# A change to a kernel

A Trainium2 kernel in raw Bass. Each change is traced through the code before it is run; then its result is given, and at the end why.

## The inputs

From the reference program:

~~~python
D_MODEL = 1024
BATCH = 1
SEQ = 256
DEPTH = 2
CTX_LEN = 256
GRID_W = 64
HEAD_DIM = D_MODEL // 16
N_FOURIER_GROUPS = 4
N_NA_HEADS = 4
N_GLA_HEADS = 4
N_GQA_HEADS = 4
N_GQA_KV_HEADS = 2
GQA_GROUP = N_GQA_HEADS // N_GQA_KV_HEADS
GLA_DK = HEAD_DIM // 2
GLA_DV = HEAD_DIM
GLA_GATE_RANK = 16
GLA_TAU = 16.0
GLA_CHUNK = 64
NA_ROWS = 8
NA_COLS = 16
Q_BLOCK = 128
D_FF = 256 * ((8 * D_MODEL // 3 + 255) // 256)
ROPE_THETA = 10000.0
EPS = 1e-6
N_MOD = 9
W_FOURIER = N_FOURIER_GROUPS * HEAD_DIM
W_NA = N_NA_HEADS * HEAD_DIM
W_GLA = N_GLA_HEADS * GLA_DV
W_GQA = N_GQA_HEADS * HEAD_DIM
D_MIX = W_FOURIER + W_NA + W_GLA + W_GQA
D_IN = sum(w for _, w in IN_LAYOUT)
N_META = 16
MIX_WIDTH = D_MODEL
FOX_WIDTH = MIX_WIDTH // 2
RET_WIDTH = MIX_WIDTH - FOX_WIDTH
FOX_HEAD_DIM = 64
FOX_HEADS = FOX_WIDTH // FOX_HEAD_DIM
RET_HEADS = 4
RET_HEAD_DIM = RET_WIDTH // RET_HEADS
D_FF_2 = -(-8 * D_MODEL // (3 * 256)) * 256
BLOCK_Q = 128
RET_CHUNK = 128
def setup_inputs(seed=0):
    out = dict(first_inputs(seed))
    for name, value in second_inputs(seed + 1).items():
        if name != "x":
            out[name + "_2"] = value
    return out
def setup_inputs(seed=0):
    import zlib
    import numpy as np
    out = dict(_drawn_inputs(seed))
    spreads = {}
    factors = {'na_q_norm': 8.0,
     'na_k_norm': 8.0,
     'na_rpb': 8.0,
     'gla_b_gate_f': 7.765,
     'gla_b_gate_b': 7.277,
     'gqa_q_norm': 8.0,
     'gqa_k_norm': 8.0,
     'ret_gn_2': 4.833,
     'ffn_norm_2': 2.835,
     'final_norm_2': 2.667}
    for name, (base, spread) in spreads.items():
        noise = np.random.default_rng([zlib.crc32(name.encode()), seed]).standard_normal(out[name].shape)
        drawn = base * np.exp(spread * noise) if base else spread * noise
        out[name] = jnp.asarray(drawn.astype(out[name].dtype))
    for name, factor in factors.items():
        out[name] = (out[name] * factor).astype(out[name].dtype)
    return out
~~~

## The kernel

This version passes the check below. Parts that the changes do not touch are left out, as marked.

~~~python
import math
from contextlib import ExitStack
import numpy as np
import concourse.bass as bass
import concourse.mybir as mybir
F32 = mybir.dt.float32
F32R = mybir.dt.float32r
I32 = mybir.dt.int32
ALU = mybir.AluOpType
ACT = mybir.ActivationFunctionType
AX = mybir.AxisListType
P = 128
D = 1024
KC = D // P
SEQ = 256
NX, NZ = 256, 256
N1 = NX + NZ
META = 16
N2 = META + SEQ
DEPTH = 2
FF = 2816
FC = FF // P
NMOD = 9
EPS = 1e-6
HD = 64
RING = 3
MOD_RING = 3
# ... lines 28 to 35 stand in the diff
NV1 = 640
PROJ1 = [("T", NAK, P, True), ("T", NAQ, P, False), ("T", GATE, 32, True), ("T", GLAK, P, True),
         ("T", NAK + 1, P, True), ("V", NAV, P, True), ("T", NAQ + 1, P, False), ("T", GLAQ, P, False),
# ... lines 39 to 47 left out
FQ, FK, RQ, RK, RG = 0, 4, 8, 12, 16
NSLOT2 = 24
FLOG = -1
# ... lines 51 to 64 left out
S_L1 = {"naq": 0, "nak": 1, "gqaq": 2, "gqak": 3, "gla": 4, "bf": 5, "bb": 6, "bmod": 7}
SW1 = 7 + NMOD * KC
S_L2 = {"attn": 0, "ffn": KC, "gn": 2 * KC, "bfg": 2 * KC + 4}
# ... lines 68 to 75 stand in the diff
C_DFTL = C_DFTD + 2 * P
DFT = C_DFTL + 2 * 2 * SEQ
C_ONES128, C_PERM128 = 0, P
# ... lines 79 to 84 left out
LEVELS = 7
def constants():
    c = np.zeros((P, CONSTS), np.float64)
# ... lines 88 to 93 stand in the diff
    c[:, C_IDENT:C_IDENT + P] = np.eye(P)
    for t, at, n in ((c, C_PERM64, HD), (d, C_PERM128, P)):
        for i in range(P):
# ... lines 97 to 106 left out
    norm = 1.0 / math.sqrt(SEQ * HD)
# ... lines 108 to 116 left out
    c[:, C_COS1:C_COS1 + SEQ] = np.tile(np.cos(ang), (4, 1))
# ... lines 118 to 141 left out
    def __init__(self, table=None, banks=None):
# ... lines 143 to 145 left out
        self.table, self.banks, self.count = {}, {}, {}
# ... lines 147 to 152 left out
def build(nc, A, old=None):
    ev = Events(*(old or (None, None)))
    ctx = ExitStack()
    with ctx:
# ... lines 157 to 164 left out
        def sem(name):
            return ctx.enter_context(nc.semaphore(name))
        def made(name, *key, by=1, frees=None, unit=None):
            if name not in ev.sems:
                ev.sems[name] = sem(name)
            ev.count[name] = ev.count.get(name, 0) + by
            ev.table[(name, *key)] = (name, ev.count[name])
            if frees is not None:
                ev.table[("free",) + frees] = (name, ev.count[name])
            if unit is not None:
                ev.table[("unit_used", unit)] = (name, ev.count[name])
            return ev.sems[name], by
        def when(name, *key):
            if ev.counting:
                return high_parts, 1
            family, value = ev.known[(name, *key)]
            if family not in ev.sems:
                ev.sems[family] = sem(family)
            return ev.sems[family], value
        def bank(*key):
            return psum[ev.bank_known.get(key, 0)]
        resid = sb("resid", KC * (META + N1)).rearrange("p (c n) -> p c n", c=KC)
        const = sb("const", CONSTS)
# ... lines 188 to 203 left out
        arena = sb("arena", 15488)
# ... lines 205 to 207 left out
        parts2 = sb("mixed_parts2", NSLOT2 * N2, F32R, over=place_of["arena"]).rearrange("p (c n) -> p c n", c=NSLOT2)
        proj2 = arena[:, 0:NSLOT2 * N2].rearrange("p (c n) -> p c n", c=NSLOT2)
        v2 = arena[:, NSLOT2 * N2:NSLOT2 * N2 + 3 * NV2].rearrange("p (t n) -> p t n", t=3)
        probs_t = arena[:, 9728:11904].rearrange("p (e k n) -> p e k n", e=2, k=4)
        probs = arena[:, 11904:13952].rearrange("p (b e n) -> p b e n", b=2, e=2)
        bias = arena[:, 13952:15488]
# ... lines 214 to 221 stand in the diff
        gates = mod_flat[:, 0:1024].rearrange("p (g n) -> p g n", g=2)
        decay = mod_flat[:, 1024:3072].rearrange("p (b g n) -> p b g n", b=2, g=2)
        decay_x = mod_flat[:, 1024:3072].rearrange("p (b g n) -> p b g n", b=4, g=2)
        cross = mod_flat[:, 1024:3072].rearrange("p (h t n) -> p h t n", h=4, t=4)
        c_cols = sb("c_cols", 2 * KC).rearrange("p (c s) -> p c s", c=KC)
# ... lines 227 to 232 left out
        mod_raw = sb("mod_raw", DEPTH * 2 * NMOD * KC).rearrange("p (l s n) -> p l s n", l=DEPTH, s=2)
        mod = sb("mod", DEPTH * 2 * NMOD * KC).rearrange("p (l s n) -> p l s n", l=DEPTH, s=2)
        dft = sb("dft", DFT)
        masks = sb("masks", LEVELS * P, I32).rearrange("p (v n) -> p v n", v=LEVELS)
        wgate = sb("wgate", DEPTH * 2 * P).rearrange("p (l n) -> p l n", l=DEPTH)
        squares = sb("squares", 2 * N1).rearrange("p (b n) -> p b n", b=2)
# ... lines 239 to 244 stand in the diff
        early_r = sb("early_parts", 2 * KC * (NX + 2), F32R, over=place_of["arena"] + 11264 * 4).rearrange(
            "p (k c n) -> p k c n", k=2, c=KC)
        stat = sb("softmax_stats", 4 * 8).rearrange("p (b e n) -> p b e n", b=2, e=2)
        one_hot = sb("one_hot", 8, F32R)
        assert top[0] <= nc.sbuf_usable_end, (top[0], nc.sbuf_usable_end)
        psum = [ctx.enter_context(nc.psum_tensor(f"bank{i}", [P, 512], F32))[:, :] for i in range(8)]
# ... lines 251 to 257 left out
        def cst(at, n=P, rows=P):
            return const[0:rows, at:at + n]
        def cst2(at, n=P, rows=P):
            return const2[0:rows, at:at + n]
        def scalar1(l, name, j=0):
            at = l * SW1 + S_L1[name] + j
            return small[:, at:at + 1]
# ... lines 265 to 267 left out
        unit_loaded = [sem(f"unit_loaded{i}") for i in range(RING)]
# ... lines 269 to 272 left out
        def after(tag):
            both = [(0, NX, 0, NX), (NX, N1, NX, N1)]
            second = [(0, N2, 0, N2)]
            name, l = tag[0], tag[-1]
# ... lines 277 to 283 stand in the diff
                return [5, 6, 7], both, META, ("ffn2", l), (l, 6)
            if name == "out1":
                return [], [(0, NX, 0, NX)], META, ("ffn2", l), (l, 6)
            if name == "ffn2" and l == 0:
                return [6, 7], both, META, ("ffn1", 1), (1, 0)
# ... lines 289 to 308 left out
        def mix_parts(l):
            hi, lo = x_parts(N1)
# ... lines 311 to 320 left out
        def norm_cols(tag, g):
            groups = after(tag)[1]
            return (groups[0][2], groups[-1][3]) if g == "all" else groups[g][2:]
        def parts_for(to):
            if to == ("ffn2", 1):
                return early_r[:, 0], early_r[:, 1]
            return x_parts(N2 if to[0] in ("b2", "ffn") else N1)
# ... lines 328 to 336 left out
        def first_pairs(l):
            out = []
            hi, lo = mix_parts(l)
            tm = ("mix1", l)
            for kind, q, k, c, vcol, at, ready in (
# ... lines 342 to 346 left out
                both = dict(c=c, ready=ready, v_ready=("v_placed", tm, VUNIT1[vcol]), mix=(("out1", l), at))
# ... lines 348 to 350 left out
                if l == 0:
                    out.append(dict(id=(kind + "z", l, c), q=proj1[:, q, NX:N1], k=proj1[:, k, NX:N1],
                                    tiles=[(0, P, 2 * NZ)], kind="twin", cols=(0, NZ),
                                    v=[(*v[t][0:2], t - 2, 0, NZ) for t in (2, 3)],
                                    hi=hi[at][:, NX:N1], lo=lo[at][:, NX:N1], last=True, **both))
# ... lines 356 to 362 left out
        def fox_pairs(l):
# ... lines 364 to 369 left out
            for c in range(4):
                out.append(dict(id=("fox", l, c), q=proj2[:, FQ + c, :], k=proj2[:, FK + c, :], tiles=tiles,
# ... lines 372 to 375 left out
                                hi=parts2[:, FQ + c, first:N2], lo=parts2[:, FK + c, first:N2],
# ... lines 377 to 404 left out
        block = ctx.enter_context(nc.Block())
        @block.sync
# ... lines 407 to 418 stand in the diff
                for s in range(RING):
                    sp.wait_ge(low_parts, turn * RING + (s + 1 - RING))
                    sp.dma_start(ring[:, s], A["stream"][turn * RING + s]).then_inc(unit_loaded[s], 16)
            for u in range(turns * RING, UNITS):
                sp.wait_ge(low_parts, u - RING + 1)
                sp.dma_start(ring[:, u % RING], A["stream"][u]).then_inc(unit_loaded[u % RING], 16)
            for g in range(2):
                sp.wait_ge(*when("final_norm", (g + 1) * KC // 2 - 1))
                cols = slice(g * KC * NX // 2, (g + 1) * KC * NX // 2)
                sp.dma_start(A["out"][:, cols], xf[:, cols]).then_inc(*made("out_stored", g, by=16))
# ... lines 429 to 438 stand in the diff
                loaded[0] = max(loaded[0], upto)
            def norm(tag):
                _, _, _, to, how = after(tag)
                if to in SCALED_LATE:
                    return
                hi, lo = parts_for(to)
                for g in groups_of(tag):
                    a, b = norm_cols(tag, g)
                    for c in range(1, KC, 2):
                        pool.wait_ge(*when("x_high" if isinstance(how[1], str) else "shifted", to, c, g))
                        pool.tensor_tensor(lo[:, c, a:b], scaled[:, c, a:b], hi[:, c, a:b].bitcast(F32),
                                           ALU.subtract).then_inc(*made("x_low_pool", to, c, g))
                        ev.table[("x_low", to, c, g)] = ev.table[("x_low_pool", to, c, g)]
            def hidden_low(tag, n, parts, l=None):
                hi, lo = hidden_parts(n, parts)
                nf = FC // parts
                for h in range(parts):
                    for f in range(nf):
                        pool.wait_ge(*when("hidden_high", tag, h, f))
                        pool.tensor_tensor(lo[:, f], fresh[:, f % 2, 0:n], hi[:, f].bitcast(F32),
                                           ALU.subtract).then_inc(*made("hidden_low", tag, h, f))
# ... lines 460 to 464 left out
            def gla_exponents(l, v, n):
# ... lines 466 to 476 left out
                pool.tensor_tensor(dq[:, :, 0, :], cv[:, :, 0, :], c_mid, ALU.subtract).then_inc(
                    *made("exponents", l, v, 0))
                pool.tensor_tensor(dq[:, :, 1, :], bv[:, :, 1, :], b_mid, ALU.subtract).then_inc(
                    *made("exponents", l, v, 1))
                pool.tensor_tensor(dk[:, :, 0, :], b_mid, bv[:, :, 0, :], ALU.subtract).then_inc(
                    *made("exponents", l, v, 2))
                pool.tensor_tensor(dk[:, :, 1, :], c_mid, cv[:, :, 1, :], ALU.subtract).then_inc(
                    *made("exponents", l, v, 3))
            def gla_decayed(l, v, n):
                pool.wait_ge(*when("decays", l, v))
                pool.tensor_tensor(decays(l, v), decays(l, v), proj1[:, GLAQ:GLAK + 1, 0:n], ALU.mult).then_inc(
                    *made("decayed", l, v))
            def gla_levels(l):
# ... lines 490 to 494 left out
                gla_exponents(l, 1, n)
                for v in range(LEVELS + 1):
# ... lines 497 to 507 stand in the diff
            c_loads(0)
            mod_loads(2 * KC + MOD_RING)
            pool.dma_start(masks, A["masks"].rearrange("p (v n) -> p v n", v=LEVELS)).then_inc(
                *made("masks_loaded", 0, by=16))
# ... lines 512 to 518 stand in the diff
                norm(("ffn1", l))
                gla_levels(l)
                pool.wait_ge(*when("gla_out", l, 1 - l, 1))
# ... lines 522 to 524 left out
                else:
                    pool.dma_start(const2, A["consts2"]).then_inc(*made("consts2_loaded", 0, by=16))
                norm(("out1", l))
                if l == 0:
                    pool.wait_ge(*when("win_max", "nax", 0, 1, 1, 1))
                    pool.dma_start(bias, A["na_bias"][1]).then_inc(*made("bias_loaded", 1, by=16))
                hidden_low(("ffn2", l), n, 2 - l, 1 if l == 0 else None)
                norm(("ffn2", l))
            for l in range(DEPTH):
# ... lines 534 to 536 left out
                if l + 1 < DEPTH:
                    norm(("ffn", l))
        @block.tensor
        def _(pe):
            taken = [0]
            bank_user = {}
# ... lines 543 to 548 stand in the diff
                ev.banks[key] = b
                return psum[b]
            unit = [0]
            def weights():
                u = unit[0]
                unit[0] += 1
                pe.wait_ge(low_parts, u + 1)
                return [w[:, u % RING].rearrange("p (b n) -> p b n", b=8) for w in (high, low)]
            def product(out, w, b, xh, xl, start, stop):
                pe.matmul(out, w[0][:, b], xh, start=start, stop=False)
                pe.matmul(out, w[0][:, b], xl, start=False, stop=False)
                return pe.matmul(out, w[1][:, b], xh, start=False, stop=stop)
            def mean_square(tag, g):
                a, b = norm_cols(tag, g)
                pe.wait_ge(*when("sumsq", *sum_key(tag, KC - 1, g)))
                pe.matmul(take("mean", tag, g)[:, 0:b - a], cst(C_ONESD), sumsq[:, a:b], start=True,
                          stop=True).then_inc(*made("mean", tag, g))
            def first_units(tag, keys, n, xh, xl, order, prev=None):
                ps = [take(*key) for key in keys]
                ws = [weights() for key in keys[:2]]
                first = unit[0] - 2
                groups = list(groups_of(prev)) if prev else [None]
                for g in groups:
                    a, b = norm_cols(prev, g) if len(groups) > 1 else (0, n)
                    def part(i, c):
                        mm = product(ps[i][:, a:b], ws[i], c, chunk(xh, c)[:, a:b], chunk(xl, c)[:, a:b],
                                     c == order[0], c == order[-1])
                        if c == order[-1] and g == groups[-1]:
                            mm.then_inc(*made(*keys[i], unit=first + i))
                    for c in order:
                        pe.wait_ge(*when("x_low", tag, c, *([] if g is None else [g])))
                        for i in range(2):
                            part(i, c)
                        if g == 0 and c == 2 and after(prev)[0]:
                            mean_square(prev, 1)
                        if g == 0 and c == 3 and late_scale(prev):
                            mean_square(prev, 0)
                    if len(keys) > 2:
                        if g == groups[0]:
# ... lines 588 to 593 stand in the diff
                late, groups, *_ = after(tag)
                if not late:
                    if not late_scale(tag):
                        mean_square(tag, 0)
# ... lines 598 to 600 left out
                for g, (a, b, _, _) in enumerate(groups):
                    for d in late:
                        p = take("down", tag, h, d, g)
                        for i in range(nb):
# ... lines 605 to 612 left out
                            if i == nb - 1:
                                mm.then_inc(*made("down", tag, h, d, g, unit=used))
                            elif used is not None:
                                mm.then_inc(*made("unit_read", used, unit=used))
# ... lines 617 to 619 left out
                assert len(held) <= RING
            def ffn(tag, n, parts, prev):
                xh, xl = parts_for(tag)
                hh, hl = hidden_parts(n, parts)
                cols = SCALED_LATE.get(tag, n)
# ... lines 625 to 630 stand in the diff
                            continue
                        for what in ("gate", "up")[h == 0 and f == 1 and begun(prev) > 2:]:
                            p = take(what, tag, h, f)
                            w = weights()
# ... lines 635 to 637 left out
                            mm.then_inc(*made(what, tag, h, f, unit=unit[0] - 1))
                    j = 0
                    for d in range(first_late(tag) if h == parts - 1 else KC):
                        p = take("down", tag, h, d)
                        for f in range(nf):
# ... lines 643 to 648 left out
                            if f < nf - 1 and j % 8 == 0:
                                mm.then_inc(*made("unit_read", unit[0] - 1, unit=unit[0] - 1))
                        mm.then_inc(*made("down", tag, h, d, unit=unit[0] - 1 if j % 8 == 0 else None))
                    if h == parts - 1:
                        late_products(tag, h, nf, w, hh, hl, range(nf))
            def project(tag, plan, i, nx, n, src, vtemp, vtiles, prev=None, halfway=None):
                xh, xl = x_parts(nx)
# ... lines 656 to 710 left out
            def scores(pr, j):
# ... lines 712 to 715 left out
                ps = [take("scores", *pr["id"], j, e) for e in range(2)]
# ... lines 717 to 731 left out
            def turn(pr, j):
                _, nq, nk = pr["tiles"][j]
# ... lines 734 to 907 left out
            def ret_stat(l, what, h):
# ... lines 909 to 911 left out
                else:
                    pe.wait_ge(*when("ret_squares", l, h))
# ... lines 914 to 939 stand in the diff
                ffn(t1, N1, 2, ("ffn2", 0) if l else ("start",))
                mixing(l, t1)
# ... lines 942 to 944 left out
            for l in range(DEPTH):
# ... lines 946 to 948 left out
                hi, lo = fox_parts()
# ... lines 950 to 953 left out
        def _(act):
            split = [0, 0]
            def split_ahead(used):
                split[1] += used
                while split[0] < min(split[1] + RING, UNITS):
                    u = split[0]
                    split[0] += 1
                    if u >= RING:
                        act.wait_ge(*when("unit_used", u - RING))
                    act.wait_ge(unit_loaded[u % RING], 16 * (u // RING + 1))
                    act.activation(high[:, u % RING], ring[:, u % RING], ACT.Copy).then_inc(high_parts, 1)
            def ln_exp():
                act.preload_act_table_set(LN_EXP)
# ... lines 967 to 971 left out
            def square(tag, d, g, *ready):
                if ready:
                    act.wait_ge(*when(*ready))
                base = after(tag)[2]
                a, b = norm_cols(tag, g)
                out = sumsq[:, a:b] if d == 0 else squares[:, d % 2, a:b]
                if d >= 3:
                    act.wait_ge(*when("sumsq", *sum_key(tag, d - 2, g)))
                act.activation(out, resid[:, d, base + a:base + b], ACT.Square).then_inc(
                    *made("resid_squares", tag, d, g))
# ... lines 982 to 990 left out
            def norm(tag, g, chunks):
                _, _, _, to, (l, m) = after(tag)
                hi, _ = parts_for(to)
                a, b = norm_cols(tag, g)
                s = stream_of(tag, g)
                for c in chunks:
                    act.wait_ge(*when("scaled", to, c, g))
                    if isinstance(m, str):
                        act.activation(hi[:, c, a:b], scaled[:, c, a:b], ACT.Copy).then_inc(*made("x_high", to, c, g))
                        continue
                    shift = mod[:, l, s, m * KC + c:m * KC + c + 1]
                    act.wait_ge(*when("mod", l, m))
                    act.activation(hi[:, c, a:b], scaled[:, c, a:b], ACT.Identity, bias=shift).then_inc(
                        *made("x_high", to, c, g))
                    if c % 2:
                        act.activation(scaled[:, c, a:b], scaled[:, c, a:b], ACT.Identity, bias=shift).then_inc(
                            *made("shifted", to, c, g))
            def early_high(tag, d):
                _, _, base, to, how = after(tag)
                hi, _ = parts_for(to)
# ... lines 1011 to 1016 left out
            def late_chunks(tag, h):
                late, _, _, to, _ = after(tag)
# ... lines 1019 to 1036 left out
            def ffn(tag, n, parts):
                hh, _ = hidden_parts(n, parts)
# ... lines 1039 to 1191 left out
            def mixing(l):
# ... lines 1193 to 1195 left out
                for k in range(MIX_STEPS):
# ... lines 1197 to 1243 left out
                    if k == len(PROJ1) + 1:
                        hi, _ = x_parts(N1)
# ... lines 1246 to 1265 left out
            def second_mixing(l):
                tp = ("b2", l)
                tiles = fox_tiles(l)
                for k in range(FOX_STEPS):
# ... lines 1270 to 1287 left out
                    if k == 2:
# ... lines 1289 to 1291 left out
                        act.activation(negc[0:8, 1, :], negc[0:8, 1, :], ACT.Ln, bias=eps_one[0:8, 1:2]).then_inc(
# ... lines 1293 to 1303 left out
            def ret_root(l, h):
                act.wait_ge(*when("ret_var", l, h))
                p = bank("ret_var", l, h)
# ... lines 1307 to 1325 stand in the diff
            for l in range(DEPTH):
                t1, tm, to, t2 = ("ffn1", l), ("mix1", l), ("out1", l), ("ffn2", l)
                n = N1 if l == 0 else NX
# ... lines 1329 to 1359 left out
        def _(dve):
            split = [0, 0]
            def split_ahead(used):
                split[1] += used
                while split[0] < min(split[1] + RING, UNITS):
                    u = split[0]
                    split[0] += 1
                    dve.wait_ge(high_parts, u + 1)
                    dve.tensor_tensor(low[:, u % RING], ring[:, u % RING], high_f[:, u % RING],
                                      ALU.subtract).then_inc(low_parts, 1)
            def mod_dot(l, j):
                n = l * NMOD * KC + j
                streams = 1 if (l == 1 and j >= 5 * KC) else 2
                dve.wait_ge(*when(f"mod_loaded{n % MOD_RING}", n))
                for s in range(streams):
# ... lines 1375 to 1377 left out
                    dots[s] = ("mod_dot", n) if s == streams - 1 else ("mod_dot_x", n)
                    dve.tensor_tensor_reduce(junk[:, s], mod_ring[:, n % MOD_RING], csilu[:, s], 1.0, 0.0,
                                             ALU.mult, ALU.add, mod_raw[:, l, s, j:j + 1]).then_inc(*made(*dots[s]))
                if j % KC == KC - 1:
                    mod_finish(l, j // KC, streams)
# ... lines 1383 to 1392 stand in the diff
                dve.scalar_tensor_tensor(mod[:, l, 0:streams, cols], mod_raw[:, l, 0:streams, cols], add, b,
                                         ALU.add, ALU.add).then_inc(*made("mod_sum", l, m))
                dve.wait_ge(*when("mod_sum", l, m))
                half = 0.5 if m in (2, 8) else 1.0
                dve.tensor_scalar(mod[:, l, 0:streams, cols], mod[:, l, 0:streams, cols], half, None,
                                  ALU.mult).then_inc(*made("mod", l, m))
            def sum_squares(tag, d, g):
                a, b = norm_cols(tag, g)
                dve.wait_ge(*when("resid_squares", tag, d, g))
                if d == 0:
                    return
                if d >= 2:
                    dve.wait_ge(*when("sumsq", *sum_key(tag, d - 1, g)))
                dve.tensor_tensor(sumsq[:, a:b], sumsq[:, a:b], squares[:, d % 2, a:b], ALU.add).then_inc(
                    *made("sumsq", tag, d, g))
                if g == "all" and d == KC - 1:
                    for k in range(2):
                        ev.table[("sumsq", tag, d, k)] = ev.table[("sumsq", tag, d, g)]
            def low_part(tag, out, c, n, whole):
                dve.wait_ge(*when("x_high", tag, c))
                dve.tensor_tensor(out[1][:, c, 0:n], whole, out[0][:, c, 0:n].bitcast(F32),
                                  ALU.subtract).then_inc(*made("x_low_dve", tag, c))
                ev.table[("x_low", tag, c)] = ev.table[("x_low_dve", tag, c)]
            def norm(tag, g, chunks):
                _, _, base, to, (l, m) = after(tag)
                hi, lo = parts_for(to)
                a, b = norm_cols(tag, g)
                s = stream_of(tag, g)
                gain = isinstance(m, str)
                if not gain:
                    dve.wait_ge(*when("mod", l, m + 1))
                dve.wait_ge(*when("rstd", (tag, g)))
                for c in chunks:
                    scale = scalar2(l, m, c) if gain else mod[:, l, s, (m + 1) * KC + c:(m + 1) * KC + c + 1]
                    dve.scalar_tensor_tensor(scaled[:, c, a:b], resid[:, c, base + a:base + b], scale,
                                             rstd[:, 0, a:b], ALU.mult, ALU.mult).then_inc(*made("scaled", to, c, g))
                    if c % 2:
                        e = c - 1
                        dve.wait_ge(*when("x_high", to, e, g))
                        high_e = hi[:, e, a:b].bitcast(F32)
                        if gain:
                            last = dve.tensor_tensor(lo[:, e, a:b], scaled[:, e, a:b], high_e, ALU.subtract)
                        else:
                            last = dve.scalar_tensor_tensor(lo[:, e, a:b], scaled[:, e, a:b],
                                                            mod[:, l, s, m * KC + e:m * KC + e + 1], high_e,
                                                            ALU.add, ALU.subtract)
                        last.then_inc(*made("x_low_dve", to, e, g))
                        ev.table[("x_low", to, e, g)] = ev.table[("x_low_dve", to, e, g)]
# ... lines 1441 to 1486 left out
            def early_low(tag, d):
                _, _, base, to, how = after(tag)
                hi, lo = parts_for(to)
# ... lines 1490 to 1500 left out
            def residual(tag, l, m, streams, h, nb, last_part, dots_of=None):
                late, groups, base, to, _ = after(tag)
# ... lines 1503 to 1507 left out
                def add(d, parts, *g):
# ... lines 1509 to 1683 left out
                dve.tensor_tensor(pr["lo"], bank("attended", *pr["id"])[:, pr["cols"][0]:pr["cols"][1]],
                                  pr["hi"].bitcast(F32),
                                  ALU.subtract).then_inc(*made("mixed_low", *pr["id"], frees=("attended", *pr["id"])))
# ... lines 1687 to 1730 left out
            def mixing(l):
# ... lines 1732 to 1735 left out
                for k in range(MIX_STEPS):
# ... lines 1737 to 1787 left out
                    if k == len(PROJ1) + 1:
                        hi, lo = x_parts(N1)
# ... lines 1790 to 1863 left out
            def second_mixing(l):
                tp = ("b2", l)
                tiles = fox_tiles(l)
                for k in range(FOX_STEPS):
# ... lines 1868 to 1885 left out
                    for h in ret_done_at(k - 1):
                        ret_low(l, h)
                    if k in tiles:
# ... lines 1889 to 1918 stand in the diff
                streams = BOTH if l == 0 else ONLY_X
                for h in ffn(t1, N1, 2, 0 if l == 0 else None):
                    residual(t1, l, 2, BOTH, h, FC // 2, h == 1, 0 if l == 0 else None)
                mixing(l)
                for c in range(2):
# ... lines 1924 to 1926 left out
                    dve.tensor_tensor(x, x, proj1[:, GLAR + c, 0:n], ALU.mult).then_inc(*made("mix_gla", l, c))
# ... lines 1928 to 1939 left out
            dve.wait_ge(*when("rstd", (("ffn", 1), 0)))
# ... lines 1941 to 1951 left out
def ffn_units(w1, w3, w2, halves):
    up = np.stack([blocks(w1), blocks(w3)], 1)
# ... lines 1954 to 1966 left out
def kernel(**inputs):
# ... lines 1968 to 1979 left out
        for name, part in order:
# ... lines 1981 to 1984 left out
    for l in range(DEPTH):
        w = a["w_in_2"][l]
        start = {FQ: 0, FK: 512, RQ: 1544, RK: 2056, RG: 3080}
        for kind, dst, width in PROJ2:
            if kind == "V":
                lo = 1024 + dst if dst < 512 else 2568 + dst - 512
            else:
                lo = 1536 if dst == FLOG else start[dst - dst % 4] + dst % 4 * P
# ... lines 1993 to 2015 left out
    for half in range(2):
        for j in range(6):
            rows = a["na_rpb"][:, :, j - 2 - half + 7]
            got = rows[:, :, col]
            na_bias[:, half, :, :, j] = np.where(inside[None, None], got, np.float32(NEG)).transpose(0, 2, 1, 3)
    na_bias = na_bias.reshape(DEPTH, P, 4 * 6 * 64)
    kept, dft, second = constants()
    tr = lambda v: v.T.reshape(KC, P, -1).transpose(1, 0, 2)
# ... lines 2024 to 2031 stand in the diff
        "small": np.concatenate(small, 1), "consts": kept, "dft": dft, "consts2": second, "masks": level_masks(),
        "wgate": wgate, "na_bias": na_bias,
    }
    arrays = {k: np.ascontiguousarray(v) for k, v in arrays.items()}
    def program(old):
        nc = bacc.Bacc("TRN2", target_bir_lowering=False, num_devices=1)
        A = {k: nc.dram_tensor(f"{k}_dram", v.shape, mybir.dt.from_np(v.dtype), kind="ExternalInput").ap()
             for k, v in arrays.items()}
        A["out"] = nc.dram_tensor("out_dram", (P, KC * NX), F32, kind="ExternalOutput").ap()
        return nc, build(nc, A, old)
    _, counted = program(None)
    nc, _ = program((counted.table, counted.banks))
# ... lines 2044 to 2046 left out
~~~

## The check

Each version is built for the chip and then run in the instruction-level simulator with its race detector on. The run must end, and the outputs must be finite and agree with the reference within bounds. A version can fail by a data race, a semaphore race, a deadlock, NaN or inf, wrong values, a read of memory that it has not written, or a refusal by the build. The simulator fills memory that was never written with NaN and refuses most reads of bytes that still belong to an earlier tile. The race detector takes semaphore waits and drains, with what follows from them, as order. Queue order serves between TensorE's matmuls and transposes, except in the row-tile case below; on another engine it does not order a compute instruction's write after an earlier compute instruction's read, whatever the distance. It also counts as data races, when nothing orders them, two engines on one PSUM bank and 32-partition quadrant, reads included; two matmuls from different row tiles of one tiling mode into one bank and quadrant; and two Pool instructions in which different Q7 cores both read or both write the same 16 partitions, the cores being counted from each operand's start partition. A wait on an engine's compute instruction covers its earlier compute instructions. Most reads of SBUF or PSUM bytes last written under another tensor's name are refused, padding included.

## Change 1, to the kernel above

~~~diff
--- before.py
+++ after.py
@@ -28,8 +28,7 @@
 UNIT = 8 * P
 NEG = -1e30
 LN_EXP = "natural_log_exp_and_others"
-FIRST_MOD = 2 * KC
-FIRST_SLOTS = 9
+FIRST_SLOTS = 4
 FOUR, NAQ, NAK, GLAQ, GLAK, GLAR, GATE, GQAQ, GQAK = 0, 2, 4, 6, 7, 8, 10, 11, 13
 NSLOT1 = 14
 NAV, GLAV, GQAV = 0, 256, 512
@@ -68,8 +67,9 @@
 SW2 = 2 * KC + 5
 S_FINAL = DEPTH * (SW1 + SW2)
 SMALL = S_FINAL + KC
-C_ONESD, C_ONES64, C_IDENT, C_PERM64 = (P * i for i in range(4))
-C_COS1 = 4 * P
+C_ONESD, C_SELECT = 0, P
+C_ONES64, C_IDENT, C_PERM64 = (P * i + 2 for i in range(1, 4))
+C_COS1 = 4 * P + 2
 C_SIN1 = C_COS1 + SEQ
 CONSTS = C_SIN1 + SEQ
 C_DFTD = 0
@@ -88,6 +88,8 @@
     f = np.zeros((P, DFT), np.float64)
     d = np.zeros((P, CONSTS2), np.float64)
     c[:, C_ONESD:C_ONESD + P] = 1.0 / D
+    for s in range(2):
+        c[s::32, C_SELECT + s] = 1.0
     half = np.arange(P) // HD
     c[:, C_ONES64:C_ONES64 + P] = (half[:, None] == half[None, :]) / HD
     d[:, C_ONES128:C_ONES128 + P] = 1.0 / P
@@ -214,8 +216,7 @@
         negc = bias[:, 0:3 * N2].rearrange("p (g n) -> p g n", g=3)
         neg_parts = sb("neg_parts", N2, F32R, over=place_of["arena"] + (13952 + 3 * N2) * 4)
         scaled = arena[:, 0:KC * N1].rearrange("p (c n) -> p c n", c=KC)
-        first_mod = arena[:, KC * N1:KC * N1 + FIRST_SLOTS * UNIT].rearrange("p (s k n) -> p s k n", s=FIRST_SLOTS, k=2)
-        first_rows = arena[0:2, 0:FIRST_MOD * P]
+        first_mod = arena[:, KC * N1:KC * N1 + FIRST_SLOTS * 2 * KC * P].rearrange("p (s k n) -> p s k n", s=FIRST_SLOTS, k=KC)
         mod_flat = sb("mod_ring", MOD_RING * D)
         mod_ring = mod_flat.rearrange("p (s n) -> p s n", s=MOD_RING)
         const2 = mod_flat[:, 0:CONSTS2]
@@ -239,6 +240,7 @@
         sumsq = sb("sumsq", N1)
         rstd = sb("rstd", 2 * N1).rearrange("p (b n) -> p b n", b=2)
         act_out = sb("act_out", 2 * N1).rearrange("p (b n) -> p b n", b=2)
+        c_wide = act_out[:, 0, 0:KC * 32].rearrange("p (c n) -> p c n", c=KC)
         fresh = sb("fresh", 2 * N1).rearrange("p (b n) -> p b n", b=2)
         row_scale = sb("row_scale", N2)
         shifted_by = sb("shifted_by", 4).rearrange("p (b n) -> p b n", b=2)
@@ -277,7 +279,7 @@
             if name in ("out2", "ffn") and l == 1:
                 return [], [(0, NX, 0, NX)], META, ("ffn", 1) if name == "out2" else None, (l, "ffn")
             if name == "start":
-                return [], both, META, ("ffn1", 0), (0, 0)
+                return list(range(KC)), both, META, ("ffn1", 0), (0, 0)
             if name == "ffn1":
                 return [6, 7], both, META, ("mix1", l), (l, 3)
             if name == "out1" and l == 0:
@@ -407,12 +409,19 @@
         def _(sp):
             sp.dma_start(c_cols, A["c_cols"].rearrange("p (c s) -> p c s", c=KC)).then_inc(
                 *made("c_cols_loaded", 0, by=16))
-            sp.dma_start(resid[:, :, META:META + NX], A["x"]).then_inc(*made("x_loaded", 0, by=16))
-            sp.dma_start(resid[:, :, META + NX:META + N1], A["ctx"]).then_inc(*made("ctx_loaded", 0, by=16))
-            sp.dma_start(const, A["consts"]).then_inc(*made("consts_loaded", 0, by=16))
+            half = KC // 2
+            for i in range(2):
+                sp.dma_start(resid[:, i * half:(i + 1) * half, META:META + NX], A["x"][:, i * half:(i + 1) * half]).then_inc(
+                    *made("x_loaded", i, by=16))
+            sp.dma_start(const[:, 0:C_ONES64], A["consts"][:, 0:C_ONES64]).then_inc(*made("consts_loaded", 0, by=16))
             sp.dma_start(small, A["small"]).then_inc(*made("small_loaded", 0, by=16))
+            for i in range(2):
+                sp.dma_start(resid[:, i * half:(i + 1) * half, META + NX:META + N1],
+                             A["ctx"][:, i * half:(i + 1) * half]).then_inc(*made("ctx_loaded", i, by=16))
             for s in range(RING):
                 sp.dma_start(ring[:, s], A["stream"][s]).then_inc(unit_loaded[s], 16)
+            sp.dma_start(const[:, C_ONES64:CONSTS], A["consts"][:, C_ONES64:CONSTS]).then_inc(
+                *made("consts_loaded", 1, by=16))
             sp.dma_start(resid[:, :, 0:META], A["meta"]).then_inc(*made("meta_loaded", 0, by=16))
             turns = UNITS // RING
             with sp.Fori(1, turns) as turn:
@@ -429,10 +438,10 @@
             sp.wait_ge(*when("out_stored", 1))
         @block.gpsimd
         def _(pool):
-            loaded = [FIRST_MOD]
+            loaded = [2 * KC]
             def mod_loads(upto):
                 for n in range(loaded[0], upto):
-                    if n >= FIRST_MOD + MOD_RING:
+                    if n >= 2 * KC + MOD_RING:
                         pool.wait_ge(*when("mod_dot", n - MOD_RING))
                     pool.dma_start(mod_ring[:, n % MOD_RING], A["w_mod"][n // (NMOD * KC), n % (NMOD * KC)]).then_inc(
                         *made(f"mod_loaded{n % MOD_RING}", n, by=16))
@@ -497,11 +506,11 @@
                     gla_decayed(l, v, n)
                     if 1 <= v < LEVELS:
                         gla_exponents(l, v + 1, n)
-            for j in range(FIRST_MOD):
-                if j >= FIRST_SLOTS:
-                    pool.wait_ge(*when("first_mod", j - FIRST_SLOTS))
-                pool.dma_start(first_mod[:, j % FIRST_SLOTS], A["w_mod_first"][j].rearrange("p (k n) -> p k n", k=2)).then_inc(
-                    *made(f"first_mod_loaded{j % FIRST_SLOTS}", j, by=16))
+            for c in range(KC):
+                if c >= FIRST_SLOTS:
+                    pool.wait_ge(*when("first_mod", c - FIRST_SLOTS))
+                pool.dma_start(first_mod[:, c % FIRST_SLOTS], A["w_mod_first"][c].rearrange("p (k n) -> p k n", k=KC)).then_inc(
+                    *made(f"first_mod_loaded{c % FIRST_SLOTS}", c, by=16))
             def c_loads(l):
                 pool.dma_start(csilu[:, 0, :], A["c"].broadcast_to([P, D])).then_inc(*made("c_loaded", l, by=16))
                 pool.dma_start(csilu[:, 1, :], A["c_ctx"].broadcast_to([P, D])).then_inc(*made("c_ctx_loaded", l, by=16))
@@ -512,7 +521,6 @@
             pool.dma_start(wgate[0:32], A["wgate"]).then_inc(*made("wgate_loaded", 0, by=16))
             pool.dma_start(dft, A["dft"]).then_inc(*made("dft_loaded", 0, by=16))
             pool.dma_start(bias, A["na_bias"][0]).then_inc(*made("bias_loaded", 0, by=16))
-            norm(("start",))
             for l in range(DEPTH):
                 n = N1 if l == 0 else NX
                 hidden_low(("ffn1", l), N1, 2, 0 if l == 0 else None)
@@ -543,6 +551,12 @@
             def take(*key):
                 b = taken[0] % 8
                 taken[0] += 1
+                if b in bank_user:
+                    pe.wait_ge(*when("free", *bank_user[b]))
+                bank_user[b] = key
+                ev.banks[key] = b
+                return psum[b]
+            def take_at(b, *key):
                 if b in bank_user:
                     pe.wait_ge(*when("free", *bank_user[b]))
                 bank_user[b] = key
@@ -588,6 +602,49 @@
                             ws.append(weights())
                         for c in order:
                             part(2, c)
+            def first_modulation(c):
+                p = take_at(5 + c % 2, "first_rows", c)
+                pe.wait_ge(*when(f"first_mod_loaded{c % FIRST_SLOTS}", c))
+                for k in range(KC):
+                    r = slice(k % 4 * 32, k % 4 * 32 + 32)
+                    mm = pe.matmul(p[r, 0:2 * P], c_wide[:, k], first_mod[:, c % FIRST_SLOTS, k], start=k < 4,
+                                   stop=k >= 4)
+                mm.then_inc(*made("first_mod", c))
+            def first_turn(c):
+                p = take_at(7, "first_turned", c)
+                pe.wait_ge(*when("first_rows_sb", c))
+                for m in range(2):
+                    mm = pe.matmul(p[:, 2 * m:2 * m + 2], fresh[:, c % 2, m * P:(m + 1) * P], cst(C_SELECT, 2),
+                                   start=True, stop=True)
+                mm.then_inc(*made("first_turned", c))
+            def start_units(tag, keys, xh, xl):
+                ps = [take(*key) for key in keys]
+                ws = []
+                def part(i, c):
+                    if c == 0:
+                        ws.append(weights())
+                    if i == 0:
+                        for g in range(2):
+                            pe.wait_ge(*when("x_low", tag, c, g))
+                    mm = product(ps[i], ws[i], c, xh[:, c], xl[:, c], c == 0, c == KC - 1)
+                    if c == KC - 1:
+                        mm.then_inc(*made(*keys[i], unit=i))
+                pe.wait_ge(*when("c_cols_silu", 0))
+                for c in range(KC):
+                    first_modulation(c)
+                    if c == 0:
+                        pe.wait_ge(*when("consts_loaded", 0))
+                    if c < 2:
+                        mean_square(("start",), c)
+                    if c >= 4:
+                        part(2, c - 4)
+                    first_turn(c)
+                    if c >= 2:
+                        part(0, c - 2)
+                        part(1, c - 2)
+                pe.wait_ge(*when("consts_loaded", 1))
+                for i, c in ((0, 6), (1, 6), (2, 4), (2, 5), (0, 7), (1, 7), (2, 6), (2, 7)):
+                    part(i, c)
             def begun(prev):
                 return 3 if len(groups_of(prev)) > 1 else 2
             def late_products(tag, h, nb, w, hi, lo, order):
@@ -625,6 +682,9 @@
                 nf = FC // parts
                 for h in range(parts):
                     for f in range(nf):
+                        if h == 0 and f == 0 and prev == ("start",):
+                            start_units(tag, [("gate", tag, 0, 0), ("up", tag, 0, 0), ("gate", tag, 0, 1)], xh, xl)
+                            continue
                         if h == 0 and f == 0:
                             first_units(tag, [("gate", tag, 0, 0), ("up", tag, 0, 0), ("gate", tag, 0, 1)][:begun(prev)],
                                         cols, xh, xl, range(KC), prev)
@@ -914,26 +974,6 @@
                     x = squares[:, h % 2, 0:N2]
                 pe.matmul(take(what, l, h)[:, 0:N2], cst2(C_ONES128), x, start=True, stop=True).then_inc(
                     *made(what, l, h))
-            pe.wait_ge(*when("c_cols_silu", 0))
-            for j in range(FIRST_MOD):
-                if j % 4 == 0:
-                    p = take("first_rows", j // 4)
-                pe.wait_ge(*when(f"first_mod_loaded{j % FIRST_SLOTS}", j))
-                for k in range(2):
-                    c = 2 * (j % 4) + k
-                    mm = pe.matmul(p[0:2, :], c_cols[:, c], first_mod[:, j % FIRST_SLOTS, k], start=(c == 0),
-                                   stop=(c == KC - 1))
-                mm.then_inc(*made("first_mod", j))
-                if j == 11:
-                    pe.wait_ge(*when("consts_loaded", 0))
-                    for g in range(2):
-                        mean_square(("start",), g)
-            p = take("first_turned")
-            for g in range(4):
-                pe.wait_ge(*when("first_rows_sb", g))
-                for j in range(4 * g, 4 * g + 4):
-                    mm = pe.transpose(p[:, 2 * j:2 * j + 2], first_rows[:, j * P:(j + 1) * P], cst(C_IDENT, 2, 2))
-            mm.then_inc(*made("first_turned"))
             for l in range(DEPTH):
                 t1, tm, to, t2 = ("ffn1", l), ("mix1", l), ("out1", l), ("ffn2", l)
                 n = N1 if l == 0 else NX
@@ -1307,19 +1347,41 @@
                 if h >= 2:
                     act.wait_ge(*when("ret_normed", l, h - 2))
                 inverse_root(rstd[:, h % 2], p, N2, ("ret", l, h), ("ret_var", l, h))
+            def first_rows(c):
+                act.wait_ge(*when("first_mod", c))
+                if c >= 2:
+                    act.wait_ge(*when("first_turned", c - 2))
+                act.activation(fresh[:, c % 2, 0:2 * P], bank("first_rows", c)[:, 0:2 * P], ACT.Copy).then_inc(
+                    *made("first_rows_sb", c, frees=("first_rows", c)))
+            def first_high(c):
+                to = ("ffn1", 0)
+                hi, _ = parts_for(to)
+                act.wait_ge(*when("mod_first", c, 0))
+                for g in range(2):
+                    a, b = norm_cols(("start",), g)
+                    act.wait_ge(*when("scaled", to, c, g))
+                    act.activation(hi[:, c, a:b], scaled[:, c, a:b], ACT.Identity, bias=mod[:, 0, g, c:c + 1]).then_inc(
+                        *made("x_high", to, c, g))
             act.wait_ge(*when("c_cols_loaded", 0))
-            act.activation(c_cols, c_cols, ACT.Silu).then_inc(*made("c_cols_silu", 0))
+            act.wait_ge(*when("c_wide_cleared"))
+            act.activation(c_wide[:, :, 0:2], c_cols, ACT.Silu).then_inc(*made("c_cols_silu", 0))
+            ln_exp()
             act.wait_ge(*when("eps_one", 1))
-            act.wait_ge(*when("x_loaded", 0))
-            act.wait_ge(*when("ctx_loaded", 0))
-            for d in range(KC):
-                square(("start",), d, "all")
-            split_ahead(0)
-            ln_exp()
             for g in range(2):
+                for d in range(KC):
+                    square(("start",), d, g, "ctx_loaded" if g else "x_loaded", d // 4)
+                first_rows(g)
                 root_of_mean(("start",), g)
-            for g in range(2):
-                norm(("start",), g, range(KC))
+            first_high(0)
+            split_ahead(1 - RING)
+            split_ahead(1)
+            first_high(1)
+            first_rows(2)
+            split_ahead(1)
+            first_high(2)
+            for c in range(3, KC):
+                first_rows(c)
+                first_high(c)
             for s in range(2):
                 act.wait_ge(*when("c_ctx_loaded" if s else "c_loaded", 0))
                 act.activation(csilu[:, s], csilu[:, s], ACT.Silu).then_inc(*made("c_silu", 0, s))
@@ -1383,10 +1445,7 @@
             dots = [None, None]
             def mod_finish(l, m, streams):
                 cols = slice(m * KC, (m + 1) * KC)
-                if l == 0 and m < 2:
-                    dve.wait_ge(*when("first_mod_raw"))
-                else:
-                    dve.wait_ge(*when("mod_dot", l * NMOD * KC + m * KC + KC - 1))
+                dve.wait_ge(*when("mod_dot", l * NMOD * KC + m * KC + KC - 1))
                 at = l * SW1 + S_L1["bmod"] + m * KC
                 b = small[:, at:at + KC].unsqueeze(1).broadcast_to([P, streams, KC])
                 add = 1.0 if m in (1, 4, 7) else 0.0
@@ -1889,30 +1948,62 @@
                         maxima(*tiles[k])
                     if k < len(PROJ2):
                         project(tp, PROJ2, k, N2, proj2, VTEMP2)
+            dve.memset(c_wide, 0.0).then_inc(*made("c_wide_cleared"))
             dve.memset(eps_one[:, 0:1], EPS).then_inc(*made("eps_one", 0))
             dve.memset(eps_one[:, 1:2], 1.0).then_inc(*made("eps_one", 1))
-            dve.wait_ge(*when("small_loaded", 0))
+            def first_shift_scale(c):
+                dve.wait_ge(*when("first_turned", c))
+                p = bank("first_turned", c)
+                for m in range(2):
+                    last = dve.tensor_scalar(mod[:, 0, :, m * KC + c], p[:, 2 * m:2 * m + 2], scalar1(0, "bmod", m * KC + c),
+                                             float(m), ALU.add, ALU.add)
+                    if m == 0:
+                        last.then_inc(*made("mod_first", c, m))
+                    else:
+                        last.then_inc(*made("mod_first", c, m, frees=("first_turned", c)))
+            def first_scaled(c):
+                dve.wait_ge(*when("mod_first", c, 1))
+                for g in range(2):
+                    a, b = norm_cols(("start",), g)
+                    dve.wait_ge(*when("rstd", (("start",), g)))
+                    dve.scalar_tensor_tensor(scaled[:, c, a:b], resid[:, c, META + a:META + b],
+                                             mod[:, 0, g, KC + c:KC + c + 1], rstd[:, 0, a:b], ALU.mult,
+                                             ALU.mult).then_inc(*made("scaled", ("ffn1", 0), c, g))
+            def first_low(c):
+                to = ("ffn1", 0)
+                hi, lo = parts_for(to)
+                for g in range(2):
+                    a, b = norm_cols(("start",), g)
+                    dve.wait_ge(*when("x_high", to, c, g))
+                    dve.scalar_tensor_tensor(lo[:, c, a:b], scaled[:, c, a:b], mod[:, 0, g, c:c + 1],
+                                             hi[:, c, a:b].bitcast(F32), ALU.add, ALU.subtract).then_inc(
+                                                 *made("x_low_dve", to, c, g))
+                    ev.table[("x_low", to, c, g)] = ev.table[("x_low_dve", to, c, g)]
+            for g in range(2):
+                for d in range(KC):
+                    sum_squares(("start",), d, g)
+                if g == 0:
+                    dve.wait_ge(*when("small_loaded", 0))
+                first_shift_scale(g)
+            first_scaled(0)
+            first_low(0)
+            split_ahead(1 - RING)
+            first_scaled(1)
+            split_ahead(1)
+            first_low(1)
+            first_shift_scale(2)
+            first_scaled(2)
+            split_ahead(1)
+            first_low(2)
+            for c in range(3, KC):
+                first_shift_scale(c)
+                first_scaled(c)
+                first_low(c)
             for l in range(DEPTH):
                 for name in ("naq", "gqaq"):
                     dve.tensor_scalar(scalar1(l, name), scalar1(l, name), HD ** -0.5, None, ALU.mult).then_inc(
                         *made("gain_scaled", l, name))
             dve.wait_ge(*when("gain_scaled", DEPTH - 1, "gqaq"))
-            for d in range(KC):
-                sum_squares(("start",), d, "all")
-            for g in range(4):
-                dve.wait_ge(*when("first_mod", 4 * g + 3))
-                dve.tensor_copy(first_rows[:, g * 512:(g + 1) * 512], bank("first_rows", g)[0:2, :]).then_inc(
-                    *made("first_rows_sb", g, frees=("first_rows", g)))
-                if g == 0:
-                    split_ahead(0)
-            dve.wait_ge(*when("first_turned"))
-            dve.tensor_copy(mod_raw[:, 0, :, 0:FIRST_MOD],
-                            bank("first_turned")[:, 0:2 * FIRST_MOD].rearrange("p (j s) -> p s j", s=2)).then_inc(
-                                *made("first_mod_raw", frees=("first_turned",)))
-            for m in range(2):
-                mod_finish(0, m, 2)
-            for g in range(2):
-                norm(("start",), g, range(KC))
             for l in range(DEPTH):
                 t1, tm, to, t2 = ("ffn1", l), ("mix1", l), ("out1", l), ("ffn2", l)
                 n = N1 if l == 0 else NX
@@ -2024,8 +2115,8 @@
     arrays = {
         "stream": np.concatenate(units, 0),
         "w_mod": np.ascontiguousarray(a["w_mod"].transpose(0, 2, 1)).reshape(DEPTH, NMOD * KC, P, D),
-        "w_mod_first": a["w_mod"][0, :, 0:FIRST_MOD * P].reshape(4, 2, P, 4, 512).transpose(3, 0, 2, 1, 4).reshape(
-            FIRST_MOD, P, D),
+        "w_mod_first": a["w_mod"][0, :, 0:2 * KC * P].reshape(KC, P, 2, KC, P).transpose(3, 1, 0, 2, 4).reshape(
+            KC, P, 2 * KC * P),
         "c_cols": np.stack([a["c"][0].reshape(KC, P).T, a["c_ctx"].reshape(KC, P).T], 2).reshape(P, 2 * KC),
         "x": tr(a["x"][0]), "ctx": tr(a["ctx"][0]), "meta": tr(a["meta_tokens_2"]),
         "c": a["c"].reshape(1, D), "c_ctx": a["c_ctx"].reshape(1, D),
~~~

### Trace

1. The hunks, in order.
- Constants: `FIRST_MOD` goes and `FIRST_SLOTS` becomes 4. `C_SELECT` (2 columns) is inserted at 128, so `C_ONES64` starts at 130 and `CONSTS` grows by 2.
- `constants()`: column `C_SELECT + s` is one on partitions s, s+32, s+64, s+96.
- Buffers: `first_mod` becomes arena columns 4096 to 12288, 4 slots of 8 x 256. `first_rows` is removed. `c_wide` is `act_out[:, 0, 0:256]`.
- `after("start")`: the late list becomes all 8 chunks.
- sync: `x`, `ctx` and `consts` each load in two DMAs, on the families `x_loaded`, `ctx_loaded` and `consts_loaded`, keys 0 and 1.
- gpsimd: `loaded` starts at `2 * KC`; 8 first-modulation loads; `norm(("start",))` removed.
- tensor: `take_at`, `first_modulation`, `first_turn`, `start_units`, using banks 0 to 7; the old prologue is removed.
- scalar: `first_rows`, `first_high`, squares per group, and `split_ahead` placed by hand.
- vector: `c_wide` memset, `first_shift_scale`, `first_scaled`, `first_low`; the `mod_finish` special case goes.
- host: `w_mod_first` has a new layout.

2. Host layout against the matmul. `reshape(KC, P, 2, KC, P).transpose(3, 1, 0, 2, 4)` gives (c, p, k, m, n), so slot row k holds 2 x 128 columns. `first_mod` has n = 8192/(4*8) = 256, which matches `p[r, 0:2 * P]`. The layout agrees.

3. `first_modulation`. The stationary operand `c_wide[:, k]` is [128, 32], and the output rows are 32*(k%4) onward. k=0 and k=4 go to rows 0-31; k=3 and k=7 to rows 96-127. `start=k < 4` opens each quadrant once, and `k >= 4` adds. Could one start clear another group's bits? The Trainium skill's PSUM page says that the zero region is the bank times the quadrants written, and here each start writes one quadrant. K is 128 throughout, so there are column tiles only and no different row tiles. Closed.

4. Reading it back. ACT copies 128 x 256 into `fresh`. `first_turn` multiplies by the select columns, so stream s sums partitions s, s+32, s+64, s+96: four partial sums of two k each. The unused rows are zeros from `dve.memset(c_wide, 0.0)`. ACT waits `c_wide_cleared` before it writes columns 0:2, and PE waits `c_cols_silu`. All bytes are written before use. The second `start=True` in bank 7 only clears bits, and nothing accumulates there.

5. Banks. `start_units` takes 0, 1, 2; the means take 3 and 4; rows use 5 and 6; turned uses 7. c=2 reuses bank 5 after `("free", "first_rows", 0)` from ACT. c=1 reuses bank 7 after `mod_first` (0,1), which carries the free. c=7 uses bank 6 after rows 5. The next `take` has taken = 5 and waits for the free of rows 6. No two engines share a bank without a wait.

6. Does the new order deadlock?
- c=0: PE runs modulation 0, then mean 0, which needs the g=0 sums. ACT does the g=0 squares, `first_rows(0)`, root 0. DVE does the sums and then `first_shift_scale(0)`, after PE's turn 0. This proceeds.
- c=1: mean 1 needs the g=1 squares, which follow root 0. PE then waits for rows 1, and ACT copies them before root 1. This proceeds.
- c=2: turn 2 needs `first_rows(2)`, after ACT's `first_high(1)`. That needs `scaled` 1, which DVE issues after `low` unit 0, and ACT has produced high unit 0 by then. DVE's unit 2 waits for ACT's unit 2, issued after rows 2. PE then runs parts 0 and 1 of chunk 0.
- c=4: part 2 of chunk 0 asks for `low_parts` 3, already issued.
- c=7: turn 7 needs rows 7, which follow `first_high(6)`; that chain needs only turn 6.
No cycle is found in the printed lines.

7. Weight units. `split_ahead(1 - RING)` gives limit -2+3 = 1, and the two calls with 1 give limits 2 and 3. Afterwards split[1] is 0 and split[0] is 3, as after the old `split_ahead(0)`. `ws` is appended in the order part(0,0), part(1,0), part(2,0), so units 0, 1, 2 agree with `unit=i`. The tail runs chunk 6 of 0 and 1; chunks 4 and 5 of 2; chunk 7 of 0 and 1; chunks 6 and 7 of 2. Every chunk runs once with c=7 last.

8. Shift, scale and norm. `tensor_scalar` adds the bias and `float(m)`, so m=1 gets the 1.0 that `mod_finish` adds. The pointer scalar is [P,1] of `small`, after `small_loaded`. `first_scaled` waits `mod_first` (c,1) and both `rstd`. `first_low` waits `x_high`, which follows `scaled`. `fresh` is rewritten at c>=2 after `first_turned` c-2. Closed.

9. Reuse of `act_out` and of `first_mod`'s arena by the ffn: stores that follow a wait on `gate` are covered, since `gate` 0,0 is issued after all eight modulations. Whether `root_of_mean` touches `act_out` is in left-out lines, as is `sum_key`.

10. The split loads. sync issues, with no wait between them, `x_loaded` 0 and `x_loaded` 1. `made` makes one semaphore per family name: `ev.sems[name]`, with count 16 for key 0 and 32 for key 1. ACT's `square(("start",), d, g, "ctx_loaded" if g else "x_loaded", d // 4)` waits for 16 at d=0 and 32 at d=4. Can 16 be reached other than by the first DMA? Both DMAs are in flight, and each adds 16 in unit steps as its engines finish. The skill's DMA page says that completion is not FIFO per issuing engine, and that a wait for 16·(k+1) can pass before DMA k has landed when DMA k+1's completions fill the count. Example: 15 from the first and 1 from the second meet the wait, and chunk 0..3 may still be landing. Nothing printed closes this.

11. Is it the same elsewhere? `ctx_loaded` 0 and 1 have the same intermediate wait. `consts_loaded` 0 and 1 share one semaphore too, and PE's `consts_loaded` 0 waits for 16 before `mean_square` and the select read. Other DMA families differ: `first_mod_loaded{c % FIRST_SLOTS}`, `mod_loaded{...}` and `unit_loaded[s]` hold one DMA in flight per semaphore, because a reload waits for the slot's use. `out_stored` also puts two DMAs on one semaphore, but sync's printed final wait is for key 1, the full 32, which no mixture can meet early. So the intermediate threshold is new.

12. Weighing. Arithmetic, banks, units and engine order hold on the printed lines. The earliest open point is the wait `x_loaded` >= 16 with two unordered DMAs on that semaphore, followed by the same at `consts_loaded` and `ctx_loaded`. It is a wait that different increments can meet, present on every schedule, and it stands ahead of the possible stale read of `resid`. The forecast is a semaphore race. What remains for a pass is that the detector might accept increments from one issuing queue as ordered, which the skill's DMA page does not support.

Verdict before the run: it fails with a semaphore race (chance of passing: 23 in 100).

### Result

The version failed with a semaphore race.

~~~text
SemaphoreRace: Activation (I-17351) waits for semaphore $106 x_loaded >= 16, which can be met by SP (I-88) (incremented it to 16) and also by SP (I-89) (incremented it to 32): on hardware the wait may pass after either.
~~~

## Trying a fix

Step 10 found this: Activation (I-17351) waits for `x_loaded` >= 16 (key 0), and SP's I-88 (to 16) and I-89 (to 32) can each meet it. Step 11 names the same slip at `ctx_loaded` and `consts_loaded`. Each DMA in flight needs its own semaphore.

~~~diff
--- before.py
+++ after.py
@@ -413,14 +413,17 @@
             for i in range(2):
                 sp.dma_start(resid[:, i * half:(i + 1) * half, META:META + NX], A["x"][:, i * half:(i + 1) * half]).then_inc(
-                    *made("x_loaded", i, by=16))
+                    *made(f"x_loaded{i}", i, by=16))
+                ev.table[("x_loaded", i)] = ev.table[(f"x_loaded{i}", i)]
             sp.dma_start(const[:, 0:C_ONES64], A["consts"][:, 0:C_ONES64]).then_inc(*made("consts_loaded", 0, by=16))
             sp.dma_start(small, A["small"]).then_inc(*made("small_loaded", 0, by=16))
             for i in range(2):
                 sp.dma_start(resid[:, i * half:(i + 1) * half, META + NX:META + N1],
-                             A["ctx"][:, i * half:(i + 1) * half]).then_inc(*made("ctx_loaded", i, by=16))
+                             A["ctx"][:, i * half:(i + 1) * half]).then_inc(*made(f"ctx_loaded{i}", i, by=16))
+                ev.table[("ctx_loaded", i)] = ev.table[(f"ctx_loaded{i}", i)]
             for s in range(RING):
                 sp.dma_start(ring[:, s], A["stream"][s]).then_inc(unit_loaded[s], 16)
             sp.dma_start(const[:, C_ONES64:CONSTS], A["consts"][:, C_ONES64:CONSTS]).then_inc(
-                *made("consts_loaded", 1, by=16))
+                *made("consts_loaded1", 1, by=16))
+            ev.table[("consts_loaded", 1)] = ev.table[("consts_loaded1", 1)]
             sp.dma_start(resid[:, :, 0:META], A["meta"]).then_inc(*made("meta_loaded", 0, by=16))
             turns = UNITS // RING
~~~

Each of the six loads now counts to 16 alone, and the table aliases keep every existing wait valid. A key 1 wait no longer covers key 0, but ACT waits for both halves of `x` and `ctx`, and PE for both parts of `consts`. Three semaphores are added. The main risk is a second fault in left-out lines, such as a use of `act_out` in `root_of_mean` while PE reads `c_wide`. Chance of passing: 77 in 100.

The patched version passed the check.

The run confirms that a semaphore per load meets the check; the patched version was not run on a chip. The patch cures the fault: each half of `x` and `ctx` and the second `consts` load counts alone, and the aliases keep the wait lines as written. It gives up no split and no overlap, only three more semaphores. The `ctx_loaded` and `consts_loaded` hunks were not tested alone. `out_stored` needs no mending: its two DMAs may share one semaphore because its printed wait asks for the full 32, so the sentence "Each DMA in flight needs its own semaphore" above holds only where a wait asks for part of the total.

## Why change 1 failed

The rule is on the Trainium skill's DMA page: one semaphore per in-flight DMA, since a later one's engine completions can fill an earlier one's count. In the kernel before the change each of these families had a single printed DMA, so no wait asked for part of a total.

A chip would be exposed too: by that page the wait can pass while part of `resid` is still stale (not run on a chip).

The trace in hindsight. Step 10 decided it, with the two thresholds on one family, the missing wait between the DMAs and the 15 + 1 example. Step 11 rightly extends it to `ctx_loaded` and `consts_loaded`; the patched version separates the two loads of all three.

Step 4's "The unused rows are zeros" holds: columns 2 to 31 of each `c_wide[:, k]` are zero, so output rows 2 to 31 of each quadrant are zero, and the select can read all 128 partitions as contraction rows.

Step 9 rested on left-out lines. The patched version keeps the banks, `c_wide` and the engine order of steps 3 to 8, so their closings hold in the simulator.

To carry over. When a change splits one DMA load into several issued without a wait between them, check each wait that asks for less than the total of their semaphore. A load that such a wait does not count needs another semaphore, or must be ordered after that wait or after the loads that it counts.
